# A change to a kernel

A Trainium2 kernel in raw Bass. Each change is traced through the code before it is run; then its result is given, and at the end why.

## The inputs

From the reference program:

~~~python
D_MODEL = 1024
BATCH = 1
SEQ = 512
DEPTH = 1
CTX_LEN = 256
GRID_W = 64
FOURIER_W = 512
FOURIER_GROUPS = 8
RWKV_W = D_MODEL - FOURIER_W
HEAD = 64
N_HEADS = RWKV_W // HEAD
N_DIR = 2
DECAY_RANK = 64
ICLR_RANK = 64
GATE_RANK = 128
D_FF = 2816
RWKV_PROJ_W = 3 * RWKV_W + N_DIR * DECAY_RANK + N_DIR * ICLR_RANK + GATE_RANK
PROJ_W = FOURIER_W + RWKV_PROJ_W
NORM_EPS = 1e-6
GN_EPS = 64e-5
KK_EPS = 1e-12
N_HEADS_2 = 8
HEAD_DIM = 64
D_ATT = N_HEADS_2 * HEAD_DIM
WIN_ROWS_MAX = 8
WIN_COLS = 16
D_CONV = 512
CONV_WIDTH = 31
N_GROUPS = 4
EXPERTS_PER_GROUP = 8
N_EXPERTS = N_GROUPS * EXPERTS_PER_GROUP
TOP_K_IN_GROUP = 2
D_EXPERT = 512
MOE_BLOCK = 128
NEG_INF = -1e30
Q0 = 0
K0 = Q0 + D_ATT
V0 = K0 + D_ATT
GLU0 = V0 + D_ATT
GA0 = GLU0 + 2 * D_CONV
GB0 = GA0 + D_MODEL
D_IN = GB0 + D_MODEL
_drawn_inputs = setup_inputs
def setup_inputs(seed=0):
    out = dict(first_inputs(seed))
    for name, value in second_inputs(seed + 1).items():
        if name != "x":
            out[name + "_2"] = value
    return out
def setup_inputs(seed=0):
    import zlib
    import numpy as np
    out = dict(_drawn_inputs(seed))
    spreads = {}
    factors = {'ctx': 3.136,
     'c_ctx': 5.579,
     'norm1_g': 2.714,
     'norm2_g': 3.098,
     'decay_w2': 8.0,
     'iclr_a2': 5.759,
     'k_k': 8.0,
     'k_a': 5.389,
     'gn_g': 8.0,
     'gn_b': 8.0,
     'fourier_g': 4.579,
     'ffn_conv_b': 6.745,
     'ctx_2': 3.907,
     'b_mod_2': 6.845,
     'norm_mix_2': 8.0,
     'rpb_2': 8.0,
     'conv_b_2': 8.0,
     'conv_ln_g_2': 8.0,
     'conv_ln_b_2': 8.0,
     'norm_ffn_2': 4.977,
     'b_router_group_2': 8.0,
     'b_router_expert_2': 8.0,
     'final_norm_2': 2.832}
    for name, (base, spread) in spreads.items():
        noise = np.random.default_rng([zlib.crc32(name.encode()), seed]).standard_normal(out[name].shape)
        drawn = base * np.exp(spread * noise) if base else spread * noise
        out[name] = jnp.asarray(drawn.astype(out[name].dtype))
    for name, factor in factors.items():
        out[name] = (out[name] * factor).astype(out[name].dtype)
    return out
~~~

## The kernel

This version passes the check below. Parts that the changes do not touch are left out, as marked.

~~~python
import collections
import itertools
import numpy as np
import concourse.bass as bass
import concourse.mybir as mybir
from concourse.alu_op_type import AluOpType as ALU
ACT = mybir.ActivationFunctionType
F32 = mybir.dt.float32
I32 = mybir.dt.int32
U32 = mybir.dt.uint32
AX = mybir.AxisListType.X
ADD, SUB, MUL, MAX = ALU.add, ALU.subtract, ALU.mult, ALU.max
P = 128
D, KD = 1024, 8
SEQ, CTX = 512, 256
ALL = CTX + SEQ
GRID_W, ROWS = 64, SEQ // 64
CH, KC = 512, 4
HEAD = 64
CHUNK = 64
N_CTX, N_CHUNK = CTX // CHUNK, ALL // CHUNK
D_FF = 2816
KF = D_FF // P
N_EXP, N_GRP, PER_GRP, D_EXP = 32, 4, 8, 512
# ... lines 25 to 34 left out
RING, SLOT = 4, 2048
FIRST_ORDER = [*range(8, 16), *range(4, 8), 16, 17, 18]
BLOCK, SPAN = 16, 32
WINDOW, BIAS_OF = (0, 8, 24, 32), (0, 1, 1, 2)
# ... lines 39 to 113 left out
def window_bias(rpb):
    q, row, col = np.arange(P)[:, None, None, None], np.arange(ROWS)[None, None, :, None], np.arange(SPAN)[None, None, None, :]
    first = np.array((0, -8, -16))[None, :, None, None]
    of_col = np.clip(first + col - q % BLOCK + 15, 0, 30)
    return np.ascontiguousarray(rpb[:, row - q // BLOCK + 7, of_col].reshape(8, P, 3 * ROWS * SPAN))
def lay_out(i):
# ... lines 120 to 141 left out
    for name, a, b in (("cc1", "c", "c_ctx"), ("cc2", "c_2", "c_ctx_2")):
        both = np.stack([one[a][0], one[b]])
# ... lines 144 to 172 left out
class Core:
    def __init__(self, nc, d, out):
        self.nc, self.d, self.out = nc, d, out
        self.mem = nc.alloc_sbuf_tensor("mem", [P, 53100], F32)
        self.psum = nc.alloc_psum_tensor("psum", [P, 4096], F32)
        self.bank = [self.psum[:, 512 * i:512 * i + 512] for i in range(8)]
# ... lines 179 to 185 left out
        self.silu = [self.mem[:, at + 16 * b:at + 16 * b + 16] for b in range(2)]
# ... lines 187 to 194 left out
        self.stream = []
# ... lines 196 to 199 left out
    def sem(self, name):
        s = self.named.pop(name, None) or self.nc.alloc_semaphore(name)
        self.live.append(s)
        return s
# ... lines 204 to 215 left out
    def slot(self, g, n=SLOT):
# ... lines 217 to 220 left out
    def put(self, name, tile, use=""):
# ... lines 222 to 225 left out
    def frees(self, numbers, sem, per=1):
# ... lines 227 to 231 left out
    def send_weights(self, sp, upto=None):
# ... lines 233 to 246 left out
    for kt in range(KD):
# ... lines 248 to 268 left out
def mod_add_bias(k, dve, bank, at, b, m0, t, n, added, value):
    four = lambda x: x.rearrange("p (j q) -> p j q", q=4)
    mod = k.mod[b][:, :, t]
    sums = bank[:, at:at + 64].rearrange("p (q j) -> p j q", q=4)[:, 0:n]
# ... lines 273 to 284 left out
    def __init__(self, k, name, src, dst, parts, gain, shift, after=None):
        self.src, self.dst, self.parts, self.gain, self.shift, self.after = src, dst, parts, gain, shift, after
        self.done = k.sem(name + "_applied")
    def apply(self, act):
        for kt in range(KD):
# ... lines 290 to 296 left out
def start_stage(k, x, work):
    nc, d = k.nc, k.d
    Q = ALL // 4
    squares = k.at(work, KD * ALL).rearrange("p (k w) -> p k w", k=KD)
    at = work + KD * ALL
    root, inverse = k.at(at, Q), k.at(at + Q, Q)
# ... lines 303 to 307 left out
    landed = [k.sem(f"start_x{i}") for i in range(4)]
    for g in range(8):
        k.freed[k.number("ada1", g)] = [(s["mod_mm"], g + 1)]
    sums = k.bank[7]
    spread = k.psum[:, 0:1024].rearrange("p (b n) -> p b n", b=2)[:, :, 0:2 * Q]
    by_t = lambda x, n: x.rearrange("p (m t) -> p m t", t=1).broadcast_to([P, n, 2])
    with nc.Block("start") as block:
# ... lines 315 to 341 left out
        def _(pe):
# ... lines 343 to 364 left out
            def turn(b):
# ... lines 366 to 408 left out
class Norm:
# ... lines 410 to 414 left out
        self.root, self.inverse = k.at(work + 1024 * n, P), k.at(work + 1024 * n + P, P)
        self.sq, self.summed, self.rooted, self.inverted, self.spread_done = (k.sem(f"{name}_{x}") for x in (
            "squared", "summed", "rooted", "inverted", "spread"))
    def square(self, act, m, src):
# ... lines 419 to 421 left out
        ins = act.activation(halved(out) if len(src.shape) == 3 else out, src, ACT.Square)
# ... lines 423 to 427 left out
        for n, bank in enumerate((self.stat, self.stat2) if self.second else (self.stat,)):
# ... lines 429 to 450 left out
def first_projection_stage(k, norm, h, u, pad_rkv, convs, decay_loads, mod_places, A, R, K, B, r, kf, kk, vf, bonus_v, chunk_decay, wd, ad, late_weights,
# ... lines 452 to 462 left out
    root, inverse = prod[:, 0:W4], prod[:, W4:2 * W4]
# ... lines 464 to 471 left out
    sums = k.psum[:, 2048:2048 + ALL]
    lengths_at = k.bank[7][:, 0:W4]
    spread_at = lambda ct: k.psum[:, 2048:4096].rearrange("p (j w) -> p j w", j=4)[:, :, W4 * (ct % 2):W4 * (ct % 2) + W4]
    pair = lambda i: 2 * (i % 3 if i < 11 else (i - 11) % 2)
# ... lines 476 to 486 left out
    with nc.Block("first_projection") as block:
# ... lines 488 to 616 left out
        def _(act):
# ... lines 618 to 621 left out
            def square(ct):
# ... lines 623 to 678 left out
        def _(dve):
# ... lines 680 to 685 left out
            slots = 0
# ... lines 687 to 755 left out
def scan_stage(k, A, R, K, B, vf, Y, chunk_decay, work, after_v, before_y, r_at, r_dram, r_stored, mixed_dram, mixed_at, loads):
    nc = k.nc
    ring = lambda at, n: k.mem[:, k.ring_at + at:k.ring_at + at + n]
    pair = lambda x, n: x.rearrange("p (q c) -> p q c", q=n)
    blocks = lambda x: x.rearrange("p (r c) -> p r c", r=32)
    N = ring(0, 4096).rearrange("p (n q c) -> p n q c", n=8, q=8)
# ... lines 762 to 765 left out
    S, tmp_p = pair(work[:, 10240:10752], 8), work[:, 10752:11008]
# ... lines 767 to 789 left out
    both = [(q, h) for q in range(8) for h in range(2)]
# ... lines 791 to 797 left out
    sums = xb_p[:, 0:4 * odds].rearrange("p (c t) -> p c t", c=KC)
# ... lines 799 to 811 left out
    with nc.Block("scan") as block_:
# ... lines 813 to 887 left out
        def _(pe):
# ... lines 889 to 962 left out
            def inverse(p, q, h, bank):
# ... lines 964 to 1148 left out
        def _(dve):
# ... lines 1150 to 1190 left out
            for p in range(N_CHUNK):
# ... lines 1192 to 1211 left out
                if p >= N_CTX:
# ... lines 1213 to 1215 left out
                    for d in range(2):
# ... lines 1217 to 1220 left out
                        first = p < N_CTX + (N_CHUNK - N_CTX) // 2
# ... lines 1222 to 1225 left out
class Residual:
# ... lines 1227 to 1229 left out
        self.summed, self.done = k.sem(name + "_summed"), k.sem(name + "_done")
# ... lines 1231 to 1235 left out
        for g, cols in pieces:
# ... lines 1237 to 1248 left out
    def square(self, act, m):
        act.wait_ge(self.done, m + 1)
        self.norm.square(act, m, self.dst[:, m])
class SevenDown:
    N, COLS = KF // 2, SEQ // 2
# ... lines 1254 to 1273 left out
    def weights(self, p, i):
        return self.k.slot(self.tile(p, i), self.N * P).rearrange("p (k m) -> p k m", k=self.N)
    def bank(self, b):
        return self.k.bank[b][:, 0:self.COLS]
    def landed(self, eng, p, *tiles):
# ... lines 1279 to 1309 left out
    def product(self, pe, bank, w, rhs, first, last, done):
        for i in range(self.N):
            ins = pe.matmul(self.bank(bank), w[:, i], rhs[:, i], start=first and i == 0, stop=last and i == self.N - 1, skip_group_check=True)
        ins.then_inc(done, 1)
# ... lines 1314 to 1349 left out
    def add(self, dve, p, row, half, bank, done):
        m = 2 * p + row
        x = self.x[:, m, self.COLS * half:self.COLS * half + self.COLS]
        dve.scalar_tensor_tensor(out=x, in0=self.bank(bank), scalar=self.gate(m), in1=x, op0=MUL, op1=ADD).then_inc(done, 1)
# ... lines 1354 to 1380 left out
    def square(self, act, norm, m):
# ... lines 1382 to 1387 left out
class SecondMod:
# ... lines 1389 to 1401 left out
        for kt in range(KD):
# ... lines 1403 to 1409 left out
    def turn(self, pe):
# ... lines 1411 to 1416 left out
    def add(self, dve):
# ... lines 1418 to 1426 left out
        gain = k.small[:, 24:40].rearrange("p (k t) -> p k t", t=2)
        dve.tensor_tensor(gain, mod[:, 8:16], by_t(k.v("norm_mix", 0, 8), 8), MUL).then_inc(self.added, 1)
        dve.wait_ge(self.added, 3)
        dve.tensor_tensor(k.small[:, 40:48], gain[:, :, 0], k.v("final_g", 0, 8), MUL).then_inc(self.added, 1)
class LateMod:
    def __init__(self, k, acc, rows, banks, buffers):
        self.k, self.acc, self.rows, self.sums, self.turned_to = k, acc, rows, *banks
# ... lines 1434 to 1436 left out
        self.landed = [k.sem(f"late_mod_landed_{i}") for i in range(3)]
    def load(self, pool, i):
        if i >= 3:
            pool.wait_ge(self.acc_done, i - 2)
        pool.dma_start(self.buffers[i % 3], self.k.d["ada2"][8 + i]).then_inc(self.landed[i % 3], 16)
    def slot(self, dve, i):
        acc = self.acc[:, 256 * i:256 * i + 256]
        w = self.buffers[i % 3].rearrange("p (k m) -> p k m", k=KD)
        dve.wait_ge(self.landed[i % 3], 16 * (i // 3 + 1))
        for kt in range(KD):
# ... lines 1447 to 1453 left out
    def sum(self, pe):
        pe.wait_ge(self.acc_done, 16)
        mod_contract(self.k, pe, self.sums, cut(self.acc)).then_inc(self.mm, 1)
    def take_rows(self, act):
        act.wait_ge(self.mm, 1)
        act.activation(self.rows, self.sums[:, :], ACT.Copy).then_inc(self.rows_done, 1)
    def turn(self, pe):
# ... lines 1461 to 1465 left out
def mix_out_stage(k, Y, bonus_v, gate_in, g2, cat, mixed, work, fourier, gate, x, x_loads, x1, norm, gains, mod):
    nc = k.nc
    squares = k.at(work + 2048, 4 * SEQ).rearrange("p (c t) -> p c t", c=4)
    root, inverse = k.at(work + 4096, P), k.at(work + 4096 + P, P)
    gates = k.at(work + 4608, 4 * SEQ).rearrange("p (c t) -> p c t", c=4)
    quarters = lambda x: x.rearrange("p (j w) -> p j w", j=4)
    s = {n: k.sem("mix_out_" + n) for n in ("sq", "var_mm", "root", "inverse", "spread", "scaled", "based",
# ... lines 1473 to 1475 left out
    with nc.Block("mix_out") as block:
        @block.sync
        def _(sp):
            k.send_weights(sp, k.number("w_out", 3) + 1)
            for to, src in x_loads:
                sp.dma_start(to, src).then_inc(s["x_in"], 16)
# ... lines 1482 to 1486 left out
        def _(pe):
            def gate_product(ct):
                pe.matmul(k.bank[4 + ct][:, :], g2[:, P * ct:P * ct + P], gate_in, start=True, stop=True).then_inc(s["gate_mm"], 1)
            def half_of(m, n):
# ... lines 1491 to 1493 left out
                for w, kt in cols[4 * n:4 * n + 4]:
                    if m == 0:
                        pe.wait_ge(s[("fourier", "done")[n]], kt % 4 + 1)
# ... lines 1497 to 1520 left out
            pe.wait_ge(s["inverse"], 1)
# ... lines 1522 to 1534 left out
            pe.wait_ge(r.done, 4)
# ... lines 1536 to 1540 left out
        def _(act):
            def square(ct):
# ... lines 1543 to 1549 left out
            for ct in range(KC):
                if ct == 2:
                    act.wait_ge(s["var_mm"], KC)
                    act.activation(root, k.bank[1][:, 0:P], ACT.Sqrt, bias=k.v("eps_gn"), scale=1.0 / HEAD).then_inc(s["root"], 1)
                act.wait_ge(s["gate_mm"], ct + 1)
# ... lines 1555 to 1559 left out
        def _(dve):
# ... lines 1561 to 1566 left out
            dve.wait_ge(s["root"], 1)
            dve.reciprocal(inverse, root).then_inc(s["inverse"], 1)
            for ct in range(KC):
# ... lines 1570 to 1578 left out
                dve.tensor_tensor(cat[:, 4 + ct], Y[:, ct], gates[:, ct], MUL).then_inc(s["done"], 1)
            dve.wait_ge(s["cleared"], 1)
            dve.tensor_copy(mod.c32[:, :, 0:2], k.silu[1].rearrange("p (k t) -> p k t", t=2)).then_inc(mod.ready, 1)
# ... lines 1582 to 1586 left out
def w_o_part(k, mix, gate, x, x4, norm, gains, shift, expert_gate, gate_row, w_router, work, r_root, experts):
    r = Residual(k, "w_o", 1, halves(k, "w_o"), mix, gate, lambda m: x[:, m], x4)
    s = {n: k.sem("w_o_" + n) for n in ("router", "gains", "shifted", "shift_sum", "router_gained", "shift_mm", "bias", "diagonal", "gate_mm", "gate_row",
                                       "logit_mm", "logit_rows", "logits", "root_turned", "normed")}
    diagonal = k.at(work, D).rearrange("p (k n) -> p k n", k=KD)
# ... lines 1592 to 1602 left out
    def tensor(pe):
        def logits(m):
            pe.wait_ge(r.done, m + 2)
# ... lines 1606 to 1610 left out
        def spread_gate(half):
            pe.wait_ge(s["diagonal"], 4 * half + 4)
# ... lines 1613 to 1617 left out
            last.then_inc(s["gate_mm"], 1)
        for m in range(KD):
            if m >= 4:
                pe.wait_ge(r.done, m - 3)
# ... lines 1622 to 1643 left out
        pe.matmul(root_bank[:, 0:4], norm.root, k.c("by_piece", 0, 4), start=True, stop=True, skip_group_check=True).then_inc(s["root_turned"], 1)
    def scalar(act):
        warm_root(k, act)
        for m in range(KD):
            if m in (2, 3):
                act.wait_ge(s["gate_mm"], m - 1)
                act.activation(gate_row[:, 512 * m - 1024:512 * m - 512], gate_bank[:, :], ACT.Copy).then_inc(s["gate_row"], 1)
            act.wait_ge(r.done, m + 1)
            norm.square(act, m, x4[:, m])
        norm.take_root(act)
    def vector(dve):
        each = lambda x: x.rearrange("p (k n) -> p k n", n=1).broadcast_to([P, KD, 64])
        dve.tensor_tensor(gains, k.mod[1][:, 32:40, 0], k.v("norm_ffn", 0, 8), MUL).then_inc(s["gains"], 1)
        for kt in range(KD):
            dve.tensor_scalar(diagonal[:, kt], k.c("ident"), expert_gate(kt), None, MUL).then_inc(s["diagonal"], 1)
        dve.wait_ge(s["router"], 16)
        dve.tensor_tensor(shifted, w_router, each(shift), MUL).then_inc(s["shifted"], 1)
# ... lines 1661 to 1680 left out
class ContextNorm:
    def __init__(self, k, x, squares, work, bank):
        self.k, self.x, self.squares, self.bank = k, x, squares, bank
        self.root, self.inverse = k.at(work, 64), k.at(work + 64, 64)
        self.landed, self.sq, self.summed, self.rooted, self.inverted, self.spread_done, self.done = (
            k.sem("context_" + n) for n in ("landed", "squared", "summed", "rooted", "inverted", "spread", "normal"))
        self.modulated = k.sem("context_modulated")
    def square(self, act):
        act.wait_ge(self.landed, 16)
# ... lines 1690 to 1692 left out
        for kt in range(KD):
# ... lines 1694 to 1699 left out
    def take_root(self, act):
        act.wait_ge(self.summed, 1)
        act.activation(self.root, self.bank[:, 128:192], ACT.Sqrt, bias=self.k.v("eps_norm"), scale=1.0 / D).then_inc(self.rooted, 1)
    def invert(self, dve):
        dve.wait_ge(self.rooted, 1)
        dve.reciprocal(self.inverse, self.root).then_inc(self.inverted, 1)
# ... lines 1706 to 1711 left out
    def normalize(self, dve):
        dve.wait_ge(self.spread_done, 1)
        r = self.bank[:, 256:512].rearrange("p (k t) -> p k t", k=1).broadcast_to([P, KD, CTX])
        dve.tensor_tensor(self.x, self.x, r, MUL).then_inc(self.done, 1)
    def modulate(self, act):
        shift, gain = self.k.mod[1], self.k.small[:, 24:40].rearrange("p (k t) -> p k t", t=2)
        act.wait_ge(self.done, 1)
        for kt in range(KD):
            act.activation(self.x[:, kt], self.x[:, kt], ACT.Identity, bias=shift[:, kt, 1:2], scale=gain[:, kt, 1:2]).then_inc(self.modulated, 1)
def ffn_stage(k, norm2, x1, gain, shift, h, hidden, work, down_args, mod, norm, context, proj):
# ... lines 1722 to 1726 left out
    s = {n: k.sem("ffn_" + n) for n in ("normal", "zeroed", "up_mm", "padded", "tap", "tapped", "silu", "hidden", "both", "total",
# ... lines 1728 to 1732 left out
    quarter = k.at(40448, 3 * P)
    total, root1, inverse1 = (quarter[:, P * i:P * i + P] for i in range(3))
    flat = lambda x: x.rearrange("p r c -> p (r c)")
    with nc.Block("ffn_up") as block:
        @block.sync
        def _(sp):
            k.send_weights(sp, k.number("w_down", 4))
            sp.wait_ge(s["up_mm"], KF)
            sp.dma_start(context.x, k.d["ctx2"]).then_inc(context.landed, 16)
# ... lines 1742 to 1749 left out
        def _(pe):
            for g in range(2, MOD_EARLY):
                mod.rows_by_product(pe, g)
            for m in range(KF):
# ... lines 1754 to 1765 left out
                last.then_inc(s["up_mm"], 1)
# ... lines 1767 to 1815 left out
        def _(act):
# ... lines 1817 to 1819 left out
            for m in range(KF + 1):
# ... lines 1821 to 1823 left out
                if m < KF:
                    act.wait_ge(s["up_mm"], m + 1)
# ... lines 1826 to 1831 left out
                if m >= 1:
                    act.wait_ge(s["tapped"], 2 * m - 1)
                    g = flat(acc[:, (m - 1) % 2, 0])
                    act.activation(g, g, ACT.Silu).then_inc(s["silu"], 1)
# ... lines 1836 to 1846 left out
            act.activation(norm.root, total, ACT.Sqrt).then_inc(norm.rooted, 1)
            act.activation(root1, norm.stat[:, 0:P], ACT.Sqrt, bias=k.v("eps_norm"), scale=1.0 / D).then_inc(s["root1"], 1)
            proj.scalar(act)
        @block.vector
        def _(dve):
            def product(m):
                dve.wait_ge(s["silu"], m + 1)
# ... lines 1854 to 1910 left out
            dve.tensor_scalar(total, norm.stat[:, 0:P], 1e-6 / D, 1e-12, MUL, ADD).then_inc(s["both"], 1)
            dve.wait_ge(s["both"], 1)
            dve.scalar_tensor_tensor(out=total, in0=norm.stat2[:, 0:P], scalar=1.0 / D, in1=total, op0=MUL, op1=ADD).then_inc(s["total"], 1)
# ... lines 1914 to 1920 left out
def block_one(k):
# ... lines 1922 to 1925 left out
    gain, shift = start_stage(k, x0, 12288)
# ... lines 1927 to 1959 left out
    x_low, x_high, mixed_at = context_of(0), context_of(10240), context_of(16384)
# ... lines 1961 to 1983 left out
def mask_bias(k, pool, bias, done):
# ... lines 1985 to 1987 left out
        ins = pool.tensor_tensor(b, b, neg, ADD)
    ins.then_inc(done, 1)
class SecondProjection:
    N, COLS = KD // 2, SEQ // 2
# ... lines 1992 to 2033 left out
    def sync(self, sp):
# ... lines 2035 to 2043 left out
        for b in range(4):
            for row in range(ROWS):
                a, to = 64 * (row % 2) + WINDOW[b], SPAN * (row % 4)
                sp.dma_start(self.v_win[to:to + SPAN, b, row // 4], self.v_tok[a:a + SPAN, 2 + row // 2]).then_inc(s["windows"], 16)
# ... lines 2048 to 2074 left out
        for kt in range(KD):
# ... lines 2076 to 2083 left out
        for kt in range(KD):
            last = pe.matmul(self.bank(self.BANKS[i % 4]), source[:, kt], w[:, kt], start=kt == 0, stop=kt == KD - 1)
        last.then_inc(self.s["values"], 1)
    def product(self, pe, bank, w, rhs, first, last, done):
        for i in range(self.N):
            ins = pe.matmul(self.bank(bank), w[:, i], rhs[:, i], start=first and i == 0, stop=last and i == self.N - 1, skip_group_check=True)
        ins.then_inc(done, 1)
# ... lines 2091 to 2201 left out
    def scalar(self, act):
        k, s, last = self.k, self.s, len(self.PAIRS) - 1
        shift, gain = k.mod[1], k.small[:, 40:48]
# ... lines 2205 to 2209 left out
        for kt in range(KD):
            act.wait_ge(s["normal"], kt + 1)
            act.activation(self.h[:, kt], self.h[:, kt], ACT.Identity, bias=shift[:, kt, 0:1], scale=gain[:, kt:kt + 1]).then_inc(s["applied"], 1)
# ... lines 2213 to 2246 left out
    def add(self, dve, p, row, half, bank, kept, done):
        dve.tensor_tensor(self.place(p, row, half), self.bank(bank), kept, ADD).then_inc(self.s[done], 1)
# ... lines 2249 to 2261 left out
        for kt in range(KD):
# ... lines 2263 to 2285 left out
        for kt in range(KD):
# ... lines 2287 to 2329 left out
def attention_stage(k, q, kf, v_ctx, v_win, att, biases, sums, work_p, work_t, reload):
    nc = k.nc
    NB, N = 3, 16
# ... lines 2333 to 2336 left out
    total, inverse = (sums[:, a:a + 16].rearrange("p (n u) -> p n u", n=2) for a in (8, 24))
    s = {n: k.sem("att_" + n) for n in ("masked", "s_mm", "biased", "neg", "exp", "turned", "pt", "av_mm", "inverse", "spread", "divisor", "out")}
    landed = [k.sem(f"att_bias_landed_{i}") for i in range(2)]
# ... lines 2340 to 2342 left out
    with nc.Block("attention") as block:
        @block.sync
        def _(sp):
            for pair in range(1, 4):
                if pair >= 2:
                    sp.wait_ge(s["biased"], 4 * (pair - 1))
                for h in range(2):
                    sp.dma_start(biases[pair % 2][:, h], k.d["window_bias"][2 * pair + h]).then_inc(landed[pair % 2], 16)
# ... lines 2351 to 2355 left out
        def _(pool):
            for pair in range(1, 4):
                pool.wait_ge(landed[pair % 2], 32 * (1 if pair < 3 else 2))
                mask_bias(k, pool, biases[pair % 2], s["masked"])
        @block.tensor
        def _(pe):
# ... lines 2362 to 2372 left out
            def turn(u):
# ... lines 2374 to 2392 left out
            def spread(pair):
                pe.wait_ge(s["inverse"], pair + 1)
                for b in range(4):
                    for h in range(2):
                        i = 2 * b + h
                        last = pe.matmul(k.bank[7][heads[h], P * b:P * b + P], inverse[:, pair % 2, i:i + 1].broadcast_to([P, 64]),
# ... lines 2399 to 2402 left out
            for u in range(N):
                turn(u)
# ... lines 2405 to 2413 left out
        def _(act):
            def exp(u):
# ... lines 2416 to 2419 left out
                if b == 0 and pair >= 2:
                    act.wait_ge(s["inverse"], pair - 1)
# ... lines 2422 to 2435 left out
        def _(dve):
# ... lines 2437 to 2448 left out
            def invert(pair):
# ... lines 2450 to 2452 left out
                dve.reciprocal(inverse[:, pair % 2], total[:, pair % 2]).then_inc(s["inverse"], 1)
# ... lines 2454 to 2472 left out
def merge_stage(k, att, conv, gate_a, gate_b, mix, norm, mean):
    nc = k.nc
    s = {n: k.sem("merge_" + n) for n in ("summed", "a", "b", "mix", "mean_mm", "mean", "mean_spread", "centred", "scaled", "silu")}
# ... lines 2476 to 2478 left out
    with nc.Block("merge") as block:
# ... lines 2480 to 2483 left out
        def _(pe):
            def products(n, m):
# ... lines 2486 to 2494 left out
                w = k.slot(g).rearrange("p (k m) -> p k m", k=4)
                for kt in range(4):
                    if n and m == 0:
                        pe.wait_ge(s["silu"], kt + 1)
# ... lines 2499 to 2507 left out
            for j in range(4):
                last = pe.matmul(k.bank[5][:, P * j:P * j + P], k.c("quarter", P * j, P), mean, start=True, stop=True, skip_group_check=True)
# ... lines 2510 to 2520 left out
        def _(act):
# ... lines 2522 to 2524 left out
            for ct in range(KC):
                act.wait_ge(s["centred"], ct + 1)
                norm.square(act, ct, conv[:, ct])
            norm.take_root(act)
            for ct in range(KC):
                act.wait_ge(s["scaled"], ct + 1)
                act.activation(conv[:, ct], conv[:, ct], ACT.Silu, bias=k.v("ln_b", ct)).then_inc(s["silu"], 1)
# ... lines 2532 to 2557 left out
def route_part(k, out, x, r_root, experts, weights, table, h_dram, work, at_rows, gather, y_blank, last_token, slot_weight):
# ... lines 2559 to 2577 left out
    own, place, over_n, expert, slot, turn, pos, weight_in = (buf(8) for _ in range(8))
    of_over, over_from, of_turn, one_turn = buf(8, 7), buf(32), buf(8, N_COLS + 1), buf(8, N_COLS)
    one_pos = k.at(at_rows + D, D).rearrange("p (q n) -> p q n", q=8)
# ... lines 2581 to 2586 left out
    tok_rows = [k.at(D * tt, D) for tt in range(4)]
    s = {n: k.sem("route_" + n) for n in ("step", "exped", "rank_in", "rank", "table_in", "table_mm", "table", "rows", "rows_out", "x_turned", "x_rows",
# ... lines 2589 to 2591 left out
    def sync(sp):
# ... lines 2593 to 2595 left out
        experts.send(sp, 8, 9)
# ... lines 2597 to 2602 left out
    def tensor(pe):
        def turn_x(i):
# ... lines 2605 to 2608 left out
            last.then_inc(s["x_turned"], 1)
# ... lines 2610 to 2630 left out
    def scalar(act):
        act.wait_ge(out.normed, 1)
        for i in range(8):
            tt, half = i // 2, slice(512 * (i % 2), 512 * (i % 2) + 512)
            act.wait_ge(s["x_turned"], i + 1)
# ... lines 2636 to 2644 left out
    def vector(dve):
        def step(ins, wait=True):
# ... lines 2647 to 2695 left out
        step(dve.tensor_tensor(chosen, X, rank, MUL), wait=False)
        step(dve.tensor_tensor(of_count, each(k.bank[1][:, 128:160], 7), every(k.c("over_at", 0, 7), 32), ALU.is_gt))
        step(dve.tensor_reduce(per_pair(own), chosen, AX, ADD), wait=False)
# ... lines 2699 to 2709 left out
        step(dve.scalar_tensor_tensor(out=slot, in0=place, scalar=float(SUBROWS), in1=own, op0=MUL, op1=ADD))
        step(dve.tensor_tensor(of_turn, each(slot, N_COLS + 1), every(k.c("turn_at", 0, N_COLS + 1), 8), ALU.is_ge))
        step(dve.tensor_reduce(turn.rearrange("p (q o) -> p q o", o=1), of_turn[:, :, 1:N_COLS + 1], AX, ADD), wait=False)
        step(dve.tensor_tensor(one_turn, of_turn[:, :, 0:N_COLS], of_turn[:, :, 1:N_COLS + 1], SUB))
        step(dve.scalar_tensor_tensor(out=pos, in0=turn, scalar=-float(P), in1=slot, op0=MUL, op1=ADD))
# ... lines 2715 to 2717 left out
        for half in range(2):
            q = slice(4 * half, 4 * half + 4)
# ... lines 2720 to 2747 left out
class Experts:
    SLOTS = 9
    def __init__(self, k, at):
        self.k, self.d = k, k.d
        self.slots = [k.at(at + 4096 * i, 4096) for i in range(7)] + [
            k.mem[:, k.ring_at + 4096 * i:k.ring_at + 4096 * (i + 1)] for i in range(2)]
        self.landed = [k.sem(f"moe_weights_landed_{i}") for i in range(self.SLOTS)]
        self.first_quarters = {name: k.sem("moe_first_quarters_" + name) for name in ("w_gate", "w_upe")}
        self.gate_mm, self.up_mm, self.down_mm = k.sem("moe_gate_mm"), k.sem("moe_up_mm"), k.sem("moe_down_mm")
        self.stream = []
        for n in range(N_TURN):
            self.stream += [(name, n, h) for name in ("w_gate", "w_upe") for h in range(2)]
            downs = [n - 1] if 0 < n < N_TURN - 2 else [n - 1, n] if n == N_TURN - 2 else [n] if n else []
            self.stream += [("w_downe", m, h) for m in downs for h in range(2)]
        self.number = {m: i for i, m in enumerate(self.stream)}
        self.last = [k.sem(f"moe_last_landed_{i}") for i in range(2)]
        self.uses = [len(range(i, len(self.stream) - 2, self.SLOTS)) for i in range(self.SLOTS)]
# ... lines 2765 to 2771 stand in the diff
            return self.view(i % self.SLOTS, name), self.landed[i % self.SLOTS], self.landings(i % self.SLOTS, i // self.SLOTS)
        slot = 2 * ("w_gate", "w_upe", "w_downe").index(name) + h
        return self.view(slot, name), self.landed[slot], self.landings(slot, self.uses[slot] + n - N_TURN)
    def load(self, sp, name, e, slot):
        src = self.d[name][bass.ds(e, 1)].rearrange("a p n -> (a p) n")
        sp.dma_start(self.slots[slot], src).then_inc(self.landed[slot], 16)
    def send(self, sp, first, end):
        for i in range(first, end):
            name, n, h = self.stream[i]
# ... lines 2781 to 2796 stand in the diff
            done = {"w_gate": self.gate_mm, "w_upe": self.up_mm, "w_downe": self.down_mm}[before]
            sp.wait_ge(done, m + 1)
    def send_last(self, sp):
        ends = [len(self.stream) - 2 + h for h in range(2)]
        for i in ends:
            self.wait_free(sp, i)
        for part in range(2):
            cols = slice(2 * D * part, 2 * D * part + 2 * D)
            for h, i in enumerate(ends):
                sp.dma_start(self.slots[i % self.SLOTS][:, cols], self.d["w_downe"][N_EXP - 2 + h][:, cols]).then_inc(self.last[part], 16)
class Gather:
    def __init__(self, k, table, h_dram, at):
        self.table, self.h_dram = table, h_dram
        self.rows = [k.at(at + D * i, D) for i in range(2)]
        self.landed = [k.sem(f"moe_gathered_{i}") for i in range(2)]
    def send(self, pool, n):
        pool.indirect_dma_start(self.rows[n % 2], None, self.h_dram, bass.IndirectOffsetOnAxis(self.table[:, n, 1:2].bitcast(U32), 0),
                                bounds_check=SEQ - 1, oob_is_err=False).then_inc(self.landed[n % 2], 16)
def moe_stage(k, out, route, experts, gain, shift, zero, table, gather_rows, y_dram, at_rows, at_work, gate_row, weights, last_token, slot_weight, x_out):
    nc = k.nc
    LAST = N_TURN - 1
    rows, gathered = gather_rows.rows, gather_rows.landed
    y = [k.at(at_rows + 2 * D + D * i, D) for i in range(2)]
    x = k.at(at_work, D).rearrange("p (k n) -> p k n", k=KD)
    act_g, hid = k.at(at_work + D, D_EXP), k.at(at_work + D + D_EXP, D_EXP)
    hid_t = k.at(4724, D_EXP).rearrange("p (k n) -> p k n", k=4)
    final_row, at_token, diagonal, y_last = (experts.slots[6][:, a:a + n] for a, n in ((0, D), (D, SEQ), (D + SEQ, SEQ), (2 * D, D)))
# ... lines 2824 to 2830 stand in the diff
    read_back = [k.sem(f"moe_read_back_{tt}") for tt in range(4)]
    halves = (slice(0, SUBROWS), slice(SUBROWS, P))
    eight = lambda x: x.rearrange("p (k n) -> p k n", k=KD)
    over_banks = (7, 4)
    sums = [k.psum[:, 512 * b:512 * b + 1024].rearrange("p (h w) -> p h w", h=2) for b in (0, 2, 5)]
    sums.append(k.psum[:, 2048:4096].rearrange("p (h w) -> p h w", h=4)[:, 0:4:3])
    def gather(pool, n):
        pool.wait_ge(s["x_turned"], n - 1)
        gather_rows.send(pool, n)
    def scatter(pool, n):
        pool.wait_ge(s["y"], n + 1)
        pool.indirect_dma_start(y_dram, bass.IndirectOffsetOnAxis(table[:, n, 0:1].bitcast(U32), 0), y[n % 2], None,
# ... lines 2843 to 2850 stand in the diff
    def both_experts(pe, bank, name, n, xs, tiles, cols=slice(0, 512)):
        pair = [experts.weights(name, n, h) for h in range(2)]
# ... lines 2853 to 2867 stand in the diff
            pe.wait_ge(s["hid"], n)
        both_experts(pe, k.bank[3], "w_upe", n, x, KD).then_inc(up_mm, 1)
    def turn_hidden(pe, n):
        pe.wait_ge(s["hid"], n + 1)
        if n:
            pe.wait_ge(s["hid_t"], n)
        for kt in range(4):
            last = pe.transpose(k.bank[4][:, P * kt:P * kt + P], hid[:, kt:D_EXP:4], k.c("ident"))
        last.then_inc(s["h_turned"], 1)
    def down(pe, n, banks=(5, 6)):
        pe.wait_ge(s["hid_t"], n + 1)
        if n:
            pe.wait_ge(s["y"], n)
        for half in range(2):
            last = both_experts(pe, k.bank[banks[half]], "w_downe", n, hid_t, 4, slice(512 * half, 512 * half + 512))
        last.then_inc(down_mm, 1)
    def last_down(pe):
        pe.wait_ge(s["hid_t"], LAST + 1)
        pe.wait_ge(s["y"], LAST)
        pair = [experts.weights("w_downe", LAST, h)[0] for h in range(2)]
        for kt in range(4):
            if kt % 2 == 0:
                pe.wait_ge(experts.last[kt // 2], 32)
            for half in range(2):
                for h in range(2):
                    last = pe.matmul(k.bank[5 + half][halves[h], :], hid_t[:, kt, halves[h]], pair[h][:, kt, 512 * half:512 * half + 512],
                                     start=kt == 0, stop=kt == 3, skip_group_check=True)
        last.then_inc(down_mm, 1)
    def act_part(act, n):
# ... lines 2897 to 2905 stand in the diff
            act.wait_ge(s["hid"], n)
        act.activation(act_g, k.bank[2][:, :], ACT.Silu).then_inc(s["silu"], 1)
    def dve_hidden(dve, n):
        dve.wait_ge(s["silu"], n + 1)
        dve.wait_ge(up_mm, n + 1)
        if n:
            dve.wait_ge(s["h_turned"], n)
        dve.tensor_tensor(hid, act_g, k.bank[3][:, :], MUL).then_inc(s["hid"], 1)
    def dve_turned(dve, n):
        dve.wait_ge(s["h_turned"], n + 1)
        if n:
            dve.wait_ge(down_mm, n)
        dve.tensor_copy(hid_t.rearrange("p k n -> p (k n)"), k.bank[4][:, :]).then_inc(s["hid_t"], 1)
    def dve_rows(dve, n, dst, banks=(5, 6)):
        dve.wait_ge(down_mm, n + 1)
        for half in range(2):
            cols = slice(512 * half, 512 * half + 512)
            ins = dve.tensor_tensor(dst[:, cols], k.bank[banks[half]][:, :], gate_row[:, cols], MUL)
        ins.then_inc(s["y"], 1)
    def dve_rows_out(dve, n, banks=(5, 6)):
        before = n // 2 + (1 if n % 2 and n < LAST else 0)
        if before:
            dve.wait_ge(stored[n % 2], 16 * before)
        dve_rows(dve, n, y[n % 2], banks)
    def over_turns(eng, run):
        eng.wait_ge(route.counted, 1)
        any_over = eng.value_load(k.over_i[0:1, OVER + 1:OVER + 2], min_val=0, max_val=OVER)
        with eng.If(any_over > 0):
            run(0)
            for o in range(1, OVER_TURNS):
                count = eng.value_load(k.over_i[0:1, OVER + 1:OVER + 2], min_val=0, max_val=OVER)
                with eng.If(count > 2 * o):
                    run(o)
    with nc.Block("w_o_and_experts") as block:
        @block.sync
        def _(sp):
            out.sync(sp)
# ... lines 2943 to 2949 stand in the diff
                n = N_TURN + o
                sp.wait_ge(down_mm, n)
                for h in range(2):
                    e = sp.value_load(k.over_i[0:1, 2 * o + h:2 * o + h + 1], min_val=0, max_val=N_EXP - 1)
                    for i, name in enumerate(("w_gate", "w_upe", "w_downe")):
                        experts.load(sp, name, e, 2 * i + h)
                sp.wait_ge(stored[o % 2], 8 * N_TURN + 16 * (o // 2 + 1))
            over_turns(sp, over)
            for h in range(2):
                sp.wait_ge(stored[h], 8 * N_TURN)
            for tt in range(4):
                src = y_dram[2 * P * tt:2 * P * (tt + 1)].rearrange("(p c) w -> p (c w)", c=2)
                sp.dma_start(yr[:, tt].rearrange("p c w -> p (c w)"), src).then_inc(read_back[tt], 16)
            for tt in range(4):
                sp.wait_ge(s["out"], tt + 1)
                sp.dma_start(k.out[P * tt:P * tt + P], yr[:, tt, 1]).then_inc(s["out_stored"], 16)
# ... lines 2966 to 2984 left out
        def _(pe):
# ... lines 2986 to 3006 left out
            pe.wait_ge(s["diagonal"], 4)
            for tt in range(4):
# ... lines 3009 to 3011 left out
                for half in range(2):
                    pe.matmul(sums[tt][:, half], diagonal[:, P * tt:P * tt + P], yr[:, tt, 1, 512 * half:512 * half + 512],
                              start=True, stop=False, skip_group_check=True)
                if tt == 0:
                    pe.wait_ge(s["y"], N_TURN)
                    pe.wait_ge(s["at_token"], 4)
                for half in range(2):
                    last = pe.matmul(sums[tt][:, half], at_token[:, P * tt:P * tt + P], y_last[:, 512 * half:512 * half + 512],
                                     start=False, stop=True, skip_group_check=True)
                last.then_inc(s["sums"], 1)
        @block.scalar
        def _(act):
# ... lines 3024 to 3033 left out
            for tt in range(4):
                act.wait_ge(s["both"], tt + 1)
                act.activation(squares, yr[:, tt, 0], ACT.Square, accum_out=total[:, tt:tt + 1]).then_inc(s["square"], 1)
                act.wait_ge(s["square"], tt + 1)
                act.activation(root[:, tt:tt + 1], total[:, tt:tt + 1], ACT.Sqrt, bias=k.v("eps_norm"), scale=1.0 / D).then_inc(s["root"], 1)
        @block.vector
        def _(dve):
            def place_weights():
                dve.scalar_tensor_tensor(out=from_tile, in0=k.c("iota", 0, 4), scalar=-float(P), in1=last_token.broadcast_to([P, 4]),
                                         op0=MUL, op1=ADD).then_inc(s["from_tile"], 1)
                dve.wait_ge(s["from_tile"], 1)
                for tt in range(4):
                    dve.tensor_scalar(at_token[:, P * tt:P * tt + P], k.c("iota", 0, P), from_tile[:, tt:tt + 1], slot_weight,
                                      ALU.is_equal, MUL).then_inc(s["at_token"], 1)
                    dve.tensor_scalar(diagonal[:, P * tt:P * tt + P], k.c("ident"), weights[:, tt, 1:2], None, MUL).then_inc(s["diagonal"], 1)
            def add_first(tt):
                dve.wait_ge(read_back[tt], 16)
                a = yr[:, tt, 0]
                dve.scalar_tensor_tensor(out=eight(a), in0=eight(a), scalar=weights[:, tt, 0:1], in1=x_out[:, :, P * tt:P * tt + P],
                                         op0=MUL, op1=ADD).then_inc(s["first"], 1)
            def add_sums(tt):
                dve.wait_ge(s["sums"], tt + 1)
                dve.wait_ge(s["first"], tt + 1)
                a = yr[:, tt, 0].rearrange("p (h w) -> p h w", h=2)
                dve.tensor_tensor(a, a, sums[tt], ADD).then_inc(s["both"], 1)
            def scale(tt):
                dve.wait_ge(s["root"], tt + 1)
                dve.reciprocal(inverse[:, tt:tt + 1], root[:, tt:tt + 1]).then_inc(s["inverse"], 1)
                dve.wait_ge(s["inverse"], tt + 1)
                dve.scalar_tensor_tensor(out=yr[:, tt, 1], in0=yr[:, tt, 0], scalar=inverse[:, tt:tt + 1], in1=final_row,
# ... lines 3064 to 3069 stand in the diff
                    dve_rows_out(dve, n - 1)
                dve_turned(dve, n)
                if n == LAST - 1:
                    dve_rows_out(dve, n)
                    place_weights()
            dve_rows(dve, LAST, y_last)
            def over(o):
                n = N_TURN + o
                dve_hidden(dve, n)
                dve_turned(dve, n)
                dve_rows_out(dve, n, over_banks)
            over_turns(dve, over)
            dve.wait_ge(s["final_row"], 16)
            add_first(0)
            add_first(1)
            add_sums(0)
# ... lines 3086 to 3094 left out
def block_two(k, proj):
# ... lines 3096 to 3109 left out
    experts = Experts(k, 10240)
# ... lines 3111 to 3114 left out
    h_dram = nc.dram_tensor("h_rows", [SEQ, D], F32, kind="Internal").ap()
    y_dram = nc.dram_tensor("y_rows", [N_PAIR, D], F32, kind="Internal").ap()
    last_token, slot_weight = k.at(4660, 1), k.at(4661, 1)
    gate_row = k.const[:, CAT["scan_l"]:CAT["scan_l"] + D]
    assert CAT["scan_l"] + D <= CAT["before"]
    gather_rows = Gather(k, table, h_dram, 0)
    norm_ffn, gains = Norm(k, "norm_ffn", 39424, k.bank[4], None), k.small[:, 48:56]
    r_root, shift = k.small[:, 56:60], m2[:, 24:32, 0]
    out = w_o_part(k, mix, lambda m: m2[:, 16 + m, 0:1], x, x4, norm_ffn, gains, shift, lambda m: m2[:, 40 + m, 0:1], gate_row, w_router, 4724, r_root,
                   experts)
    zero = k.sem("moe_zero")
    route = route_part(k, out, x4, r_root, experts, weights, table, h_dram, 4724, 38912, gather_rows.send,
                       (k.at(3 * D, D), zero), last_token, slot_weight)
    moe_stage(k, out, route, experts, lambda kt: gains[:, kt:kt + 1], lambda kt: m2[:, 24 + kt, 0:1], zero, table, gather_rows, y_dram, 0, 38912,
              gate_row, weights, last_token, slot_weight, x4)
def order_of_use(k):
    for g in range(8):
        k.put("ada1", g)
    slots = iter(range(8, 24))
    for i, m in enumerate(FIRST_ORDER):
        k.put("w_in", m)
        for g in itertools.islice(slots, 2 if i == 7 else 1):
# ... lines 3137 to 3166 left out
def kernel(**inputs):
# ... lines 3168 to 3172 left out
    out = nc.dram_tensor("out", [SEQ, D], F32, kind="ExternalOutput").ap()
    build(nc, d, out)
    r = run_bass_kernel_spmd(nc, [{f"in_{name}": a for name, a in arrays.items()}], core_ids=[0])
    return r.results[0]["out"].reshape(1, SEQ, D)
~~~

## The check

Each version is built for the chip and then run in the instruction-level simulator with its race detector on. The run must end, and the outputs must be finite and agree with the reference within bounds. A version can fail by a data race, a semaphore race, a deadlock, NaN or inf, wrong values, a read of memory that it has not written, or a refusal by the build. The simulator fills memory that was never written with NaN and refuses most reads of bytes that still belong to an earlier tile.

## Change 1, to the kernel above

~~~diff
--- before.py
+++ after.py
@@ -2765,7 +2765,7 @@
     def view(self, slot, name):
         return self.slots[slot].rearrange("p (k n) -> p k n", k=4 if name == "w_downe" else KD)
     def landings(self, slot, use):
-        return 16 * (use + 1) + (48 if slot < 4 and use >= 1 else 0)
+        return 16 * (use + 1) + (48 if slot < 8 and use >= 1 else 0)
     def weights(self, name, n, h):
         if n < N_TURN:
             i = self.number[name, n, h]
@@ -2781,16 +2781,17 @@
             self.wait_free(sp, i)
             self.load(sp, name, 2 * n + h, i % self.SLOTS)
     def send_quarters(self, sp):
-        for pair, name, done in ((0, "w_gate", self.gate_mm), (2, "w_upe", self.up_mm)):
-            for quarter in range(4):
-                if quarter < 3:
-                    sp.wait_ge(self.first_quarters[name], quarter + 1)
-                else:
-                    sp.wait_ge(done, 1)
-                for slot in (pair, pair + 1):
-                    to, n, h = self.stream[self.SLOTS + slot]
-                    cols = slice(D * quarter, D * quarter + D)
-                    sp.dma_start(self.slots[slot][:, cols], self.d[to][2 * n + h][:, cols]).then_inc(self.landed[slot], 16)
+        for turn in range(2):
+            for first, name, done in ((0, "w_gate", self.gate_mm), (2, "w_upe", self.up_mm)):
+                for quarter in range(4):
+                    if quarter < 3:
+                        sp.wait_ge(self.first_quarters[name], 3 * turn + quarter + 1)
+                    else:
+                        sp.wait_ge(done, turn + 1)
+                    for slot in (4 * turn + first, 4 * turn + first + 1):
+                        to, n, h = self.stream[self.SLOTS + slot]
+                        cols = slice(D * quarter, D * quarter + D)
+                        sp.dma_start(self.slots[slot][:, cols], self.d[to][2 * n + h][:, cols]).then_inc(self.landed[slot], 16)
     def wait_free(self, sp, i):
         if i >= self.SLOTS:
             before, m, _ = self.stream[i - self.SLOTS]
@@ -2824,7 +2825,7 @@
     yr = k.mem[:, k.ring_at:k.ring_at + 8192].rearrange("p (t c w) -> p t c w", t=4, c=2)
     squares = k.at(0, D)
     total, root, inverse, from_tile = (k.small[:, a:a + 4] for a in (0, 4, 8, 12))
-    s = {n: k.sem("moe_" + n) for n in ("x_turned", "x", "silu", "hid", "h_turned", "hid_t", "y", "final_row", "from_tile", "at_token", "diagonal", "first", "sums", "both", "square", "root", "inverse",
+    s = {n: k.sem("moe_" + n) for n in ("x_turned", "x", "x_even", "x_odd", "silu", "hid", "h_turned", "hid_t", "y", "final_row", "from_tile", "at_token", "diagonal", "first", "sums", "both", "square", "root", "inverse",
                                         "out", "out_stored")}
     gate_mm, up_mm, down_mm = experts.gate_mm, experts.up_mm, experts.down_mm
     stored = [k.sem(f"moe_stored_{i}") for i in range(2)]
@@ -2843,8 +2844,8 @@
                                 bounds_check=N_PAIR - 1, oob_is_err=False).then_inc(stored[n % 2], 16)
     def turn_x(pe, n):
         pe.wait_ge(gathered[n % 2], 16 * (n // 2 + 1))
-        if n:
-            pe.wait_ge(s["x"], n)
+        if n > 1:
+            pe.wait_ge(s["x"], n - 1)
         for kt in range(KD):
             last = pe.transpose(k.bank[kt // 4][:, P * (kt % 4):P * (kt % 4) + P], rows[n % 2][:, P * kt:P * kt + P], k.c("ident"))
         last.then_inc(s["x_turned"], 1)
@@ -2853,15 +2854,17 @@
         for _, landed, value in pair:
             pe.wait_ge(landed, value)
         for kt in range(tiles):
+            if n == 0 and name == "w_gate":
+                pe.wait_ge(s["x_even" if kt % 2 == 0 else "x_odd"], kt // 2 + 1)
             for h in range(2):
                 last = pe.matmul(bank[halves[h], :], xs[:, kt, halves[h]], pair[h][0][:, kt, cols],
                                  start=kt == 0, stop=kt == tiles - 1, skip_group_check=True)
-            if n == 0 and name != "w_downe" and kt in (1, 3, 5):
+            if n < 2 and name != "w_downe" and kt in (1, 3, 5):
                 last.then_inc(experts.first_quarters[name], 1)
         return last
     def gate_up(pe, n):
-        pe.wait_ge(s["x"], n + 1)
         if n:
+            pe.wait_ge(s["x"], n)
             pe.wait_ge(s["silu"], n)
         both_experts(pe, k.bank[2], "w_gate", n, x, KD).then_inc(gate_mm, 1)
         if n:
@@ -2897,9 +2900,16 @@
         act.wait_ge(s["x_turned"], n + 1)
         if n:
             act.wait_ge(up_mm, n)
-        for kt in range(KD):
+        for kt in range(0, KD, 1 if n else 2):
             ins = act.activation(x[:, kt], k.bank[kt // 4][:, P * (kt % 4):P * (kt % 4) + P], ACT.Identity, bias=shift(kt), scale=gain(kt))
-        ins.then_inc(s["x"], 1)
+            if n == 0:
+                ins.then_inc(s["x_even"], 1)
+        if n:
+            ins.then_inc(s["x"], 1)
+    def dve_first_part(dve):
+        dve.wait_ge(s["x_turned"], 1)
+        for kt in range(1, KD, 2):
+            dve.tensor_scalar(x[:, kt], k.bank[kt // 4][:, P * (kt % 4):P * (kt % 4) + P], gain(kt), shift(kt), MUL, ADD).then_inc(s["x_odd"], 1)
     def act_silu(act, n):
         act.wait_ge(gate_mm, n + 1)
         if n:
@@ -2943,7 +2953,7 @@
             route.sync(sp)
             sp.wait_ge(gathered[0], 16)
             experts.send_quarters(sp)
-            experts.send(sp, 13, len(experts.stream) - 2)
+            experts.send(sp, 17, len(experts.stream) - 2)
             experts.send_last(sp)
             sp.dma_start(final_row, k.d["final_row"]).then_inc(s["final_row"], 16)
             def over(o):
@@ -3064,6 +3074,7 @@
                                          op0=MUL, op1=MUL).then_inc(s["out"], 1)
             out.vector(dve)
             route.vector(dve)
+            dve_first_part(dve)
             for n in range(N_TURN):
                 dve_hidden(dve, n)
                 if 0 < n < LAST:
~~~

### Trace

1. The diff, hunk by hunk:
   - `landings` adds 48 for slots 0 to 7, not 0 to 3, from use 1 on.
   - `send_quarters` runs two turns, over slots 0-3 and 4-7, with waits on `first_quarters`, `gate_mm` and `up_mm`.
   - Two semaphores are new, `x_even` and `x_odd`.
   - `turn_x` waits on `x` only for n > 1, for n - 1.
   - `both_experts` waits per kt on the new semaphores at n = 0 for `w_gate`, and increments `first_quarters` for n < 2.
   - `gate_up` waits for `x` at n, only when n > 0.
   - `act_part(0)` takes even kt; `dve_first_part` takes odd kt, reading banks 0 and 1.
   - `send` starts at 17, and the vector block calls `dve_first_part` after `route.vector`.

2. Stream numbering. n = 0 gives gate 0,1 and up 2,3. n = 1 gives gate 4,5, up 6,7 and down(0) 8,9. n = 2 gives gate 10,11, up 12,13 and down(1) 14,15. Index 16 is gate(3) h0. With `SLOTS = 9`, slots 0-3 receive 9-12 and slots 4-7 receive 13-16. The next index is 17, in slot 8. `send(sp, 17, ...)` neither skips nor repeats one.

3. Is each quarter free when it is overwritten? A slot has 4096 columns; a gate or up view has eight kt of 512, so a quarter of 1024 columns is two kt. In turn 1, slots 4,5 hold gate(1). Its kt 1, 3 and 5 bring `first_quarters["w_gate"]` to 4, 5, 6, and the waits are `3 * 1 + quarter + 1`, thus 4, 5, 6. Quarter 3 waits `gate_mm >= 2`, the end of gate(1). Slots 6,7 repeat this with up(1) and `up_mm >= 2`. The increment sits on the h = 1 matmul, after h = 0, and the Trainium skill (TensorE) states that matmuls complete in program order. Free in all four quarters.

4. Landing counts. Slot 4 gets 16 at use 0, then 4 * 16 = 64, total 80; `landings(4, 1)` is 32 + 48 = 80. Use 2 is 96 on both sides. Slot 7 behaves alike; slot 8 stays 16, 32, 48. For over turns, slots 4,5 ask `16 * (uses + o + 1) + 48`, matching single loads after the quartered one. The first wait, 16, cannot be met by a quarter, since quarters go out only after PE has passed it. The later wait needs the full sum, so it is not a partial count.

5. Can the SP queue block for ever? Formerly 13 and 14 needed `gate_mm >= 2`, and 15 and 16 `up_mm >= 2`. Turn 1 needs the same progress. PE at n = 1 uses indices 4-7, and down(0) uses 8 and 9. Index 9 is issued in turn 0, before any turn-1 wait, and index 8 earlier by `experts.send(sp, 8, 9)`. No cycle appears.

6. `x` counting. `act_part(0)` no longer increments `x`; `act_part(n)` leaves it at n. `gate_up(1)` waits 1, `gate_up(8)` waits 8 and `gate_up(15)` waits 15, each meaning that its own part is done. `turn_x(2)` waits 1 and `turn_x(15)` waits 14, the previous part. Over turns keep the same sequence.

7. First turn. ACT produces kt 0, 2, 4, 6 as `x_even` 1-4; DVE produces 1, 3, 5, 7 as `x_odd` 1-4. PE waits `kt // 2 + 1`: kt 0 needs even 1, kt 1 odd 1, kt 6 even 4, kt 7 odd 4. Every x slice is written before its matmul. The up product follows on the same PE queue, so it needs no repeated wait.

8. Does `turn_x(1)`, now without an `x` wait, overwrite banks 0 and 1 while DVE still reads? Once `gate_up(0)` has been issued, PE has met even 4 and odd 4, which closes both readers. The PE loop that orders `turn_x(1)` against `gate_up(0)` is left out. The printed text shows no contrary order, so no fault is established.

9. `act_part(1)` rewrites odd slices that DVE wrote. It waits `up_mm >= 1`, which follows PE's reads, themselves after `x_odd`. Write and reuse are ordered. `dve_hidden(0)` writes `hid` at `at_work + D + D_EXP`, away from x.

10. New operands. `tensor_scalar` reads one fp32 PSUM tensor and two fp32 `[P, 1]` scalars and writes fp32 SBUF; VectorE allows this. It computes `bank * gain + shift`, the same affine as ACT's Identity. `gains` is written early in `out.vector` and `shift` is already used by DVE for `shifted`. The exact wait on `gains` is left out, but a whole routing pass separates the two and `x_turned` is downstream of the table that this pass makes.

11. Who held x's bytes at 38912-39935? `norm_ffn` starts at 39424, inside x; its root and inverse are at 40448-40703, outside x. `norm.root` is read by the `root_turned` matmul in `out`, before `turn_x(0)` on PE, and DVE writes only after `x_turned >= 1`. That wait also follows the gather from `h_dram`. The remaining route buffers in this region are partly left out; the printed `one_pos` starts at `at_rows + D`, outside x.

12. Bank use. ACT reads bank 0 at columns 0 and 256 while DVE may read 128 and 384; bank 1 likewise. Nothing orders these reads. The Trainium skill (PSUM) says ScalarE-read against VectorE-read on one bank and quadrant collides on hardware. The columns are disjoint and both accesses are reads, so no value depends on their order, and an address-based race detector has no pair to report. The passing code's `spread_at` alternates 192-column halves within the same four banks, which hints at, without proving, tolerance of two engines in one bank. This stays the main risk.

13. Weighing. Counts, slot contents, waits and values close. The riskiest new access is DVE's read of banks 0 and 1 beside ACT's. Its overwrite is closed by `pe.wait_ge(s["x_even" if kt % 2 == 0 else "x_odd"], kt // 2 + 1)`, while the read pair itself remains a possible bank conflict. The forecast is a pass, with a bank conflict as the leading alternative.

Verdict before the run: it passes the check (chance of passing: 62 in 100).

### Result

The version failed with a data race.

~~~text
PsumBankConflict: PSUM bank conflict (core 0): Activation READ(psum) and the earlier DVE READ(psum) both use PSUM bank 0, partitions 0-31, and nothing orders them: the earlier instruction is DVE instruction #1523 and engine Activation is only synchronized with DVE instructions through #1515.
Prior Instruction I-14888 : DVE TensorScalarPtr out=[dt.float32@mem_set+51155:[[53100, 128], [1, 128]]] in=[dt.float32@psum_set+384:[[4096, 128], [1, 128]], dt.float32@mem_set+3526:[[53100, 128], [1, 1]], dt.float32@mem_set+3433:[[53100, 128], [1, 1]]] op0=AluOpType.mult reverse0=False op1=AluOpType.add reverse1=False apply_transpose=False is_tensor_scalar_addr=False is_scalar_tensor_tensor=False is_tensor_tensor_scan=False negate_second_output=False  update:S[moe_x_odd]++1
Current Instruction I-14299 : ACT Activation wait:S[moe_x_turned]>=1 out=[dt.float32@mem_set+50771:[[53100, 128], [1, 128]]] in=[dt.float32@psum_set:[[4096, 128], [1, 128]], dt.float32@mem_set+3427:[[53100, 128], [1, 1]], dt.float32@mem_set+3523:[[53100, 128], [1, 1]], 0] func=ActivationFunctionType.Identity  update:S[moe_x_even]++1
~~~

## Trying a fix

Step 12 found it: ACT's current read is kt 0 at `psum_set` column 0, DVE's prior instruction #1523 reads kt 3 at column 384, both in bank 0. Each waits only on `x_turned`. A repair must give each engine its own bank; splitting by halves keeps both working.

~~~diff
--- before.py
+++ after.py
@@ -2856,5 +2856,5 @@
         for kt in range(tiles):
             if n == 0 and name == "w_gate":
-                pe.wait_ge(s["x_even" if kt % 2 == 0 else "x_odd"], kt // 2 + 1)
+                pe.wait_ge(s["x_even" if kt < 4 else "x_odd"], kt % 4 + 1)
             for h in range(2):
                 last = pe.matmul(bank[halves[h], :], xs[:, kt, halves[h]], pair[h][0][:, kt, cols],
@@ -2901,5 +2901,5 @@
         if n:
             act.wait_ge(up_mm, n)
-        for kt in range(0, KD, 1 if n else 2):
+        for kt in range(KD if n else 4):
             ins = act.activation(x[:, kt], k.bank[kt // 4][:, P * (kt % 4):P * (kt % 4) + P], ACT.Identity, bias=shift(kt), scale=gain(kt))
             if n == 0:
@@ -2909,5 +2909,5 @@
     def dve_first_part(dve):
         dve.wait_ge(s["x_turned"], 1)
-        for kt in range(1, KD, 2):
+        for kt in range(4, KD):
             dve.tensor_scalar(x[:, kt], k.bank[kt // 4][:, P * (kt % 4):P * (kt % 4) + P], gain(kt), shift(kt), MUL, ADD).then_inc(s["x_odd"], 1)
     def act_silu(act, n):
~~~

In the first turn ACT reads kt 0 to 3, all in bank 0, and DVE reads kt 4 to 7, all in bank 1. Each semaphore still reaches 4, and the waits `kt % 4 + 1` ask for 1 to 4 in slice order. The remaining risk is the left-out order of `turn_x(1)` and `gate_up(0)`: if the turn comes first, PE overwrites banks still being read. That order is likely sound, so a pass is favoured. Chance of passing: 82 in 100.

The patched version passed the check.

The run confirms that giving ACT bank 0 and DVE bank 1 removes the conflict, and that the guess about `turn_x(1)`, whose order is left out, did no harm in the simulator; the patched version was not run on a chip. The patch cures the fault and adds no wait. The try said that a repair must give each engine its own bank; that is too strict, since a wait that orders the two engines' reads of a shared bank would also remove the fault. It gives up the alternation of slices between the engines, so `x_even` and `x_odd` now count lower and upper slices. Renaming the two semaphores would make their names fit.

## Why change 1 failed

The rule that decides the case stands in the message and in the Trainium skill (PSUM): two engines on one bank and 32-partition quadrant at once collide, reads against reads and disjoint columns included. In the kernel before the change ACT alone read all eight pieces, which protected them. A chip would be harmed if the reads overlap: that page gives error 1004 and mostly wrong data in colliding reads.

The trace in hindsight. Step 12 found the pair and cited the right page, then dismissed it: "an address-based race detector has no pair to report". That the checker goes by address was assumed; the section on the check does not say so. Step 12 also said that "no value depends on their order", while the page it cites says that colliding readers mostly get wrong data.

Its comfort from `spread_at` was empty: that line gives column ranges, names no two unordered engines, and the width 192 for `W4` is not in the printed lines. Step 8 asked only about PE overwriting the banks; step 7 listed the even and odd pieces without mapping them to banks. Doing `kt // 4` for both loops gives ACT banks 0, 0, 1, 1 and DVE banks 0, 0, 1, 1, with `x_turned` as the only semaphore that `act_part(0)` and `dve_first_part` wait on before these reads. Step 13 then ranked a fault with no closing line below a pass. The counts of steps 2 to 6 agree with the printed code.

To carry over. When PSUM accesses are split between two engines, map each engine's pieces to banks and require that something orders them wherever they share a bank and quadrant, even for reads and for disjoint columns.
